# A change to a kernel

A Trainium2 kernel in raw Bass. Each change is traced through the code before it is run; then its result is given, and at the end why.

## The inputs

From the reference program:

~~~python
D_MODEL = 1024
BATCH = 1
SEQ = 128
DEPTH = 2
DEC_BATCH = 1
DEC_SEQ = 512
PAST_LEN = 128
GRID_W = 64
N_AB_LAYERS = (DEPTH + 1) // 2
N_CD_LAYERS = DEPTH // 2
MIX_WIDTH = D_MODEL
HEAD_DIM = 64
ROPE_THETA = 10000.0
RMS_EPS = 1e-6
Q_BLOCK = 128
CONV_W = 4
CONV_LEFT = 2
CONV_RIGHT = CONV_W - 1 - CONV_LEFT
LRU_WIDTH = MIX_WIDTH // 2
LRU_BLOCKS = 8
LRU_BW = LRU_WIDTH // LRU_BLOCKS
LRU_C = 8.0
DIFF_HEADS = (MIX_WIDTH // 2) // (2 * HEAD_DIM)
DIFF_QK = DIFF_HEADS * 2 * HEAD_DIM
DIFF_V = DIFF_HEADS * 2 * HEAD_DIM
IN_AB = 2 * LRU_WIDTH + 2 * DIFF_QK + DIFF_V
DELTA_HEADS = 4
DELTA_DK = (MIX_WIDTH // 2) // DELTA_HEADS
DELTA_DV = DELTA_DK
DELTA_WIDTH = DELTA_HEADS * DELTA_DV
DELTA_CONV_CH = 2 * DELTA_HEADS * DELTA_DK + DELTA_WIDTH
DELTA_CHUNK = 64
GQA_HEADS = (MIX_WIDTH // 2) // HEAD_DIM
GQA_KV_HEADS = 2
GQA_GROUP = GQA_HEADS // GQA_KV_HEADS
GQA_WIDTH = GQA_HEADS * HEAD_DIM
N_EXPERTS = 16
EC_CAPACITY_FACTOR = 2
EXPERT_FF = D_MODEL // 2
~~~

The reference program's inputs, by name, type and shape:

~~~text
x_prompt: float32 [1, 128, 1024]
x_sample: float32 [1, 512, 1024]
state_lru: float32 [1, 1, 2, 512]
cache_diff_k: float32 [1, 1, 128, 4, 2, 64]
cache_diff_v: float32 [1, 1, 128, 4, 128]
state_delta: float32 [1, 1, 2, 4, 128, 128]
cache_gqa_k: float32 [1, 1, 128, 2, 64]
cache_gqa_v: float32 [1, 1, 128, 2, 64]
c: float32 [1, 1024]
c_ctx: float32 [1024]
norm1_g: float32 [2, 1024]
norm2_g: float32 [2, 1024]
w_mod: float32 [2, 1024, 6144]
b_mod: float32 [2, 6144]
w_in_ab: float32 [1, 1024, 2560]
lru_conv_w: float32 [1, 4, 512]
lru_conv_b: float32 [1, 512]
lru_wa: float32 [1, 2, 8, 64, 64]
lru_ba: float32 [1, 2, 512]
lru_wi: float32 [1, 2, 8, 64, 64]
lru_bi: float32 [1, 2, 512]
lru_lam: float32 [1, 2, 512]
diff_q_gain: float32 [1, 64]
diff_k_gain: float32 [1, 64]
diff_lam: float32 [1, 4, 64]
diff_sub_gain: float32 [1, 128]
w_in_cd: float32 [1, 1024, 2832]
delta_conv_w: float32 [1, 4, 1536]
delta_a_log: float32 [1, 2, 4]
delta_dt_bias: float32 [1, 2, 4]
delta_norm_g: float32 [1, 128]
gqa_q_gain: float32 [1, 64]
gqa_k_gain: float32 [1, 64]
w_out: float32 [2, 1024, 1024]
router_w: float32 [2, 1024, 16]
exp_w1: float32 [2, 16, 1024, 512]
exp_w3: float32 [2, 16, 1024, 512]
exp_w2: float32 [2, 16, 512, 1024]
~~~

## The kernel

This version passes the check below. Parts that the changes do not touch are left out, as marked.

~~~python
from contextlib import ExitStack
import concourse.bass as bass
from concourse import mybir
F32 = mybir.dt.float32
U32 = mybir.dt.uint32
ACT = mybir.ActivationFunctionType
ALU = mybir.AluOpType
AX_X = mybir.AxisListType.X
P = 128
D = 1024
KD = D // P
NS, NP = 512, 128
T = NS + NP
NT = T // P
ST = NS // P
HD = 64
PADW = NS + NP + 6
PS0, PP0 = 2, NS + 5
UW = PADW - 3
UP0 = NS + 3
NE, CAPS, CAPP = 16, 64, 16
CAP = CAPS + CAPP
FF = 512
FT = FF // P
# ... lines 25 to 28 left out
WHOLE = ("ident", "ones", "cum0", "cum1", "block")
BLOCKS = ["ident", "neg0", "neg1"] + [f"level{e}{s}" for e in range(2) for s in range(6)]
# ... lines 31 to 35 left out
    def add(self, name, pair=None):
# ... lines 37 to 49 left out
def build(nc, io, outs):
    with ExitStack() as ctx:
# ... lines 52 to 54 left out
        def S(name):
            if name not in sems:
                sems[name] = ctx.enter_context(nc.semaphore("s_" + name))
            return sems[name]
# ... lines 59 to 80 left out
        strips = sb("strips", [P, NE])
        sm = sb("sm", [P, 640])
        AR = 23480
        arena = sb("arena", [P, AR])
        C = {n: cst[:, i, :] for i, n in enumerate(WHOLE)}
        C64 = {n: cst64[:, i, :] for i, n in enumerate(BLOCKS)}
        ident, ones = C["ident"], C["ones"]
        def ar(off, *shape):
            n = 1
            for x in shape:
                n *= x
            assert off + n <= AR, (off, n)
            v = arena[:, off:off + n]
            if len(shape) == 2:
                v = v.rearrange("p (a b) -> p a b", b=shape[1])
            elif len(shape) == 3:
                v = v.rearrange("p (a b c) -> p a b c", b=shape[1], c=shape[2])
            return v
# ... lines 99 to 106 left out
        hs = sm[:, 0:8]
        nlam = sm[:, 8:9]
        hba, hbi = sm[:, 16:24], sm[:, 24:32]
        spt = sm[:, 32:112]
        stl = sm[:, 112:120]
        smx = sm[:, 120:160]
# ... lines 113 to 116 left out
        ssq = sm[:, 160:200]
        sps = sm[:, 200:208]
        anl = sm[:, 208:216]
# ... lines 120 to 130 left out
        def filled(eng, name):
            pair, n = units.of[name]
            eng.wait_ge(pair_full[pair], n)
            return PSUM[:, pair, :]
        def release(ins, name):
            ins.then_inc(pair_free[units.of[name][0]], 1)
        def emptied(eng, name):
            pair, n = units.of[name]
            eng.wait_ge(pair_free[pair], n)
# ... lines 140 to 175 left out
        for l in range(2):
# ... lines 177 to 183 left out
            for s in range(6):
                slot_uses[s] += NE // 2
# ... lines 186 to 222 left out
        def setup_late_dma(act):
# ... lines 224 to 237 left out
            for l in range(2):
                act.dma_start(wr[:, l, :, 0:NE], io["router_w"][l].rearrange("(k p) e -> p k e", p=P)).then_inc(q, 16)
        wg = ar(10000, 16, P).rearrange("p (q c) m -> p q c m", c=4)
        def setup_gates_dma(act):
            q = S("late_here")
            for r in range(2):
                for i, w in enumerate(("lru_wa", "lru_wi")):
                    for half in range(2):
                        src = io[w][0, r].rearrange("(t h) c d -> h c t d", h=2)[half]
                        act.dma_start(wg[64 * half:64 * half + 64, 2 * r + i, :, 64 * half:64 * half + 64],
                                      src).then_inc(q, 16)
        LATE_ALL = 16 * (19 + 8)
        def setup_pe(pe):
            pe.wait_ge(S("cols_here"), 16 * 3)
            ps = take(pe, "cols")
            pe.transpose(ps[:, 0:P], ar(6000, 128), ident)
            finish(pe.transpose(ps[:, 512:628], ar(6200, 128)[0:116, :], ident[0:116, 0:116]), "cols")
# ... lines 255 to 257 left out
        def keep_busy(pe, ps, n):
            for _ in range(n):
                pe.matmul(ps[:, 0:512], ident, cst[:, 0:4, :].rearrange("p a b -> p (a b)"), start=True, stop=True)
        def flip_in_pe(pe, tag):
            for k in range(KD):
                ps = take(pe, (tag, k))
                for t in range(NT):
                    last = pe.transpose(ps[:, t * P:t * P + P], rows[:, t, k * P:k * P + P], ident)
                finish(last, (tag, k))
        def mark(v):
            return v.memset(smx[:, 36:37], 0.0)
        def copy(eng, dst, src):
            return eng.activation(dst, src, ACT.Copy) if eng is nc.scalar else eng.tensor_copy(dst, src)
        def flip_in_read(eng, tag, part):
            for k in range(part, KD, 2):
                release(copy(eng, xT[:, k, :], filled(eng, (tag, k))[:, 0:T]), (tag, k))
# ... lines 274 to 288 left out
        negl = sm[:, 216:224]
# ... lines 290 to 303 left out
        def setup_dve(v, step):
# ... lines 305 to 310 left out
            release(v.tensor_copy(cA[:, :], ps[:, 0:P]), "cols")
            v.tensor_reduce(strips[:, :], ident.rearrange("p (q r) -> p r q", r=32)[:, 0:NE, :], AX_X, ALU.add)
            flip_in_read(v, "x_in", 1)
        def setup_late_dve(v, step):
# ... lines 315 to 327 left out
            step(v.tensor_tensor(sps[:, 4:5], sps[:, 3:4], sps[:, 2:3], ALU.subtract))
# ... lines 329 to 332 left out
        def setup_pool(g):
            g.wait_ge(S("zeroed"), 1)
            filled(g, ("mod_rows", 3))
            for half, tiles in enumerate((slice(0, 2), slice(2, NT))):
# ... lines 337 to 340 left out
        modsum = sm[:, 616:624]
# ... lines 342 to 356 left out
        def mod_turn_pe(pe, i, pair=None):
# ... lines 358 to 360 left out
            for f in range(4):
                last = pe.transpose(ps[:, f * P:f * P + P], mrow[i % 2][:, f * P:f * P + P], ident)
            finish(last, u)
        def mod_act(act, i):
# ... lines 365 to 367 left out
            release(copy(act, mrow[i % 2], filled(act, u)[:, 0:512]), u)
# ... lines 369 to 380 left out
        def late_mod_turn(pe, i, row):
# ... lines 382 to 384 left out
            for f in range(4):
                last = pe.transpose(ps[:, f * P:f * P + P], row[:, f * P:f * P + P], ident)
# ... lines 387 to 392 left out
        def late_mod_dve(v, step, i):
            u = ("late_turn", i)
            mod_sums(v, step, i, b_filled(v, u))
            b_release(mark(v), u)
        def mod_sums(v, step, i, ps):
            _, l, m, h = all_mods[i]
            c0 = 8 * m + 4 * h
# ... lines 400 to 402 left out
            b = cA[:, 32 + 48 * l + c0:32 + 48 * l + c0 + 4].unsqueeze(2).broadcast_to((P, 4, 2))
            step(v.tensor_tensor(modt[:, l, c0:c0 + 4, :], sums, b, ALU.add))
# ... lines 405 to 410 left out
        def mod_keep_act(act, i):
            u = ("mod", i)
            ps = filled(act, u)[:, 0:512].rearrange("p (f q r) -> p f q r", q=4, r=32)[:, :, :, 0:2]
            release(act.activation(mod_raw(i), ps, ACT.Copy), u)
        def mod_kept_dve(v, step, i):
            _, l, m, h = all_mods[i]
            emptied(v, ("mod", i))
            c0 = 8 * m + 4 * h
            sums = modsum.rearrange("p (f g) -> p f g", g=2)
            step(v.tensor_reduce(sums, mod_raw(i).rearrange("p f q r -> p f r q"), AX_X, ALU.add))
            b = cA[:, 32 + 48 * l + c0:32 + 48 * l + c0 + 4].unsqueeze(2).broadcast_to((P, 4, 2))
            step(v.tensor_tensor(modt[:, l, c0:c0 + 4, :], sums, b, ALU.add))
# ... lines 423 to 427 left out
        def mod_dve(v, step, i):
            _, l, m, h = all_mods[i]
            u = ("mod", i)
            c0 = 8 * m + 4 * h
# ... lines 432 to 436 left out
            b = cA[:, 32 + 48 * l + c0:32 + 48 * l + c0 + 4].unsqueeze(2).broadcast_to((P, 4, 2))
            if i == 0:
                emptied(v, "cols")
            release(v.tensor_tensor(modt[:, l, c0:c0 + 4, :], sums, b, ALU.add), u)
# ... lines 441 to 453 left out
        seg = ((0, NS), (NS, T))
# ... lines 455 to 467 left out
        root5 = sm[:, 9:14]
        diag5 = ar(20000, T)
        def norm_spread_pe(pe, l, n):
# ... lines 471 to 473 left out
            pe.matmul(ps[:, 0:NS], ones, diag5[:, 0:NS], start=True, stop=True)
            finish(pe.matmul(ps[:, NS:T], ones, diag5[:, NS:T], start=True, stop=True), u)
        def norm_spread_act(act, l, n):
            u = ("nrb", l, n)
            release(copy(act, rstd, filled(act, u)[:, 0:T]), u)
# ... lines 479 to 501 left out
        def norm_root_act(act, l, n):
            ps = filled(act, ("nrm", l, n))
            release(act.activation(root5, ps[:, 0:NT], ACT.Sqrt, scale=1.0 / D, bias=1e-6), ("nrm", l, n))
            if (l, n) == (0, 1):
                mod_act(act, 14)
        def norm_shift_act(act, l, n):
            for k in H_ACT:
                normed(act, l, n, k)
                for g in range(2):
                    a, b = seg[g]
# ... lines 512 to 520 left out
        def norm_rstd_dve(v, step, l, n):
            emptied(v, ("nrm", l, n))
            step(v.reciprocal(root5, root5))
            v.tensor_tensor(diag5.rearrange("p (t c) -> p t c", c=P), ident.unsqueeze(1).broadcast_to((P, NT, P)),
                            root5.unsqueeze(2).broadcast_to((P, NT, P)), ALU.mult).then_inc(S("n_diag"), 1)
        def norm_scale_dve(v, l, n):
            def shifted(k):
                normed(v, l, n, k)
                for g in range(2):
                    a, b = seg[g]
# ... lines 531 to 543 left out
        def proj_T_one(pe, l, c, f):
# ... lines 545 to 549 left out
            if l == 0 and c == 0 and f == 0:
                for k in range(KD):
                    h_here(pe, l, 0, k)
                    pe.matmul(ps[:, 0:NS], lhs(k), hT[:, k, 0:NS], start=(k == 0), stop=(k == KD - 1))
                    last = pe.matmul(ps[:, NS:T], lhs(k), hT[:, k, NS:T], start=(k == 0), stop=(k == KD - 1))
                finish(last, u)
                return
            mmk(pe, ps[:, 0:NS], lhs, lambda k: hT[:, k, 0:NS])
            finish(mmk(pe, ps[:, NS:T], lhs, lambda k: hT[:, k, NS:T]), u)
# ... lines 559 to 583 left out
        def read_T_one(eng, l, c, dst, f, padded):
            u = ("pT", l, c, f)
            ps = filled(eng, u)
            if padded:
                copy(eng, dst[:, f, PS0:PS0 + NS], ps[:, 0:NS]).then_inc(S("pad_evac" + str(f % 2)), 1)
                release(copy(eng, dst[:, f, PP0:PP0 + NP], ps[:, NS:T]), u)
            else:
                release(copy(eng, dst[:, f, :], ps[:, 0:T]), u)
# ... lines 592 to 595 left out
        def read_R_one(eng, l, c, dst, tp):
# ... lines 597 to 600 left out
            release(copy(eng, dst[:, 2 * tp:2 * tp + m, :], ps.rearrange("p (a b) -> p a b", a=2)[:, 0:m, 0:n]), u)
# ... lines 602 to 609 left out
        def pads_dve(v, step, pad):
            step(v.memset(pad[:, :, 0:2], 0.0))
            step(v.memset(pad[:, :, PS0 + NS:PP0], 0.0))
            step(v.memset(pad[:, :, PADW - 1:PADW], 0.0))
        def conv_dve(v, step, out, src, w, b):
            if b is None:
                step(v.tensor_scalar(out, src[:, 0:UW], w(0), None, ALU.mult))
            else:
                step(v.tensor_scalar(out, src[:, 0:UW], w(0), b, ALU.mult, ALU.add))
            for tap in range(1, 4):
                ins = v.scalar_tensor_tensor(out=out, in0=src[:, tap:tap + UW], scalar=w(tap), in1=out,
# ... lines 621 to 624 left out
        def gates_pe(pe, i):
# ... lines 626 to 629 left out
            for q in (2 * (i % 2), 2 * (i % 2) + 1):
                u = ("gate", ct, q)
                ps = take(pe, u)
                pe.matmul(ps[:, 0:NS], wg[:, q, ct, :], uT[:, ct, 0:NS], start=True, stop=True)
                finish(pe.matmul(ps[:, NS:UW], wg[:, q, ct, :], uT[:, ct, NS:UW], start=True, stop=True), u)
        def lru_gates_act(act, step, i):
# ... lines 636 to 642 left out
            release(act.activation(tr, filled(act, ("gate", ct, 2 * d))[:, 0:UW], ACT.Tanh, scale=0.5,
                                   bias=hba[:, c8:c8 + 1]), ("gate", ct, 2 * d))
            release(act.activation(ti, filled(act, ("gate", ct, 2 * d + 1))[:, 0:UW], ACT.Tanh, scale=0.5,
# ... lines 646 to 796 left out
        def lru_scan_dve(v, step, j):
# ... lines 798 to 803 left out
            r = slice(None, None, 1 if d == 0 else -1)
            step(v.tensor_tensor_scan(h[:, 0:NS][:, r], a[:, 0:NS][:, r], ti[:, 0:NS][:, r],
# ... lines 806 to 811 left out
            if d == 1:
                step(v.tensor_tensor(uT[:, ct, 0:NS], hfb[0][:, 0:NS], hfb[1][:, 0:NS], ALU.add))
                step(v.tensor_tensor(uT[:, ct, NS:T], hfb[0][:, UP0:UW], hfb[1][:, UP0:UW], ALU.add))
        pscr = ar(19728, NT * 8, HD)
        oscr = ar(19728, 512)
        def rope_dve(v, step, x, nh, scr):
# ... lines 818 to 821 left out
            for t in range(ST):
# ... lines 823 to 828 left out
                v.tensor_tensor(x1[:, t], a, b, ALU.subtract)
# ... lines 830 to 840 left out
        def hn_act(act, src, scr, eps_scale, ss):
            hn_count[0] += 1
            k = hn_count[0]
            act.activation(scr, src, ACT.Square).then_inc(S("hn_sq"), 1)
# ... lines 845 to 864 left out
        def o_apply(v, step, x, rs, gain, gate_rows=None):
            x4 = x.rearrange("p (h d) -> p h d", d=P)
            step(v.tensor_tensor(x4, x4, rs.unsqueeze(2).broadcast_to((P, 4, P)), ALU.mult))
            ins = v.tensor_tensor(x4, x4, gain.unsqueeze(1).broadcast_to((P, 4, P)), ALU.mult)
            if gate_rows is not None:
                step(ins)
                ins = v.tensor_tensor(x, x, gate_rows, ALU.mult)
# ... lines 872 to 879 left out
        def diff_act(act, step):
            act.wait_ge(S("y_first"), 4)
            for h in range(4):
                release(copy(act, kT[:, h, :], filled(act, ("kT", h))[:, 0:768]), ("kT", h))
            def exps(i, c):
# ... lines 885 to 889 left out
                release(act.activation(pb[i % 2][:, c, 0:n], filled(act, u)[:, 0:n], ACT.Exp,
                                       bias=nmax(i, c), accum_out=psum_of(i, c)), u)
            def dy_read(t):
                u = ("dyT", t)
                release(copy(act, hT[:, 4:8, t * P:t * P + P],
                             filled(act, u)[:, 0:512].rearrange("p (h c) -> p h c", c=P)), u)
            def turned(i):
# ... lines 897 to 900 left out
                release(copy(act, aT[i % 2][:, 0:n], filled(act, u)[:, 0:n]), u)
            for i in range(len(ITS) + 4):
                if i < len(ITS):
                    exps(i, 0)
                if 0 <= i - 2 < len(ITS):
                    turned(i - 2)
# ... lines 907 to 924 left out
        def diff_rows_dve(v, step, j):
# ... lines 926 to 930 left out
            mark(v).then_inc(S(("dq_done", "cache_k_ready")[j]), 1)
            rope_dve(v, step, x[:, 0:ST], 8, ar(2584, 2048))
            if j:
                mark(v).then_inc(S("qk_rows"), 1)
        def diff_dve(v, step):
# ... lines 936 to 938 left out
            for h in range(4):
                release(v.tensor_copy(qT[:, h, :], filled(v, ("qT", h))[:, 0:T]), ("qT", h))
# ... lines 941 to 955 left out
            def rows_out(i):
                t, h = ITS[i]
                release(v.tensor_scalar(osb[:, t, h * P:h * P + P], filled(v, ("do", i))[:, 0:P], rsum(i), None,
# ... lines 959 to 981 left out
        def diff_pe(pe):
# ... lines 983 to 986 left out
            for h in range(4):
                u = ("kT", h)
                ps = take(pe, u)
                c = slice(h * P, h * P + P)
                pe.transpose(ps[:, 0:P], dk_c[:, c], ident)
                for t in range(NT):
                    last = pe.transpose(ps[:, (t + 1) * P:(t + 2) * P], kr[:, t, c], ident)
# ... lines 994 to 996 left out
                for t in range(NT):
                    last = pe.transpose(ps[:, t * P:t * P + P], qr[:, t, c], ident)
# ... lines 999 to 1025 left out
            def dy_turn(t):
# ... lines 1027 to 1029 left out
                for h in range(4):
                    last = pe.transpose(ps[:, h * P:h * P + P], osb[:, t, h * P:h * P + P], ident)
                finish(last, u)
            def turn(i):
# ... lines 1034 to 1036 left out
                for j in range(NT if ITS[i][0] < ST else 1):
                    last = pe.transpose(ps[:, j * P:j * P + P], pb[i % 2][:, 0, j * P:j * P + P], ident)
# ... lines 1039 to 1041 left out
            for i in range(len(ITS) + 3):
                if i < len(ITS):
                    scores(i, 0)
                if 0 <= i - 2 < len(ITS):
                    turn(i - 2)
                if i < 2:
                    keep_busy(pe, PSUM[:, 2, :], 3 if i == 0 else 2)
                if i < len(ITS):
                    scores(i, 1)
                if 0 <= i - 3 < len(ITS):
                    rows(i - 3)
            keep_busy(pe, bank_of(7), 3)
            for t in range(NT):
                dy_turn(t)
        def layer0_outputs(g):
            g.wait_ge(S("cache_k_ready"), 1)
            g.dma_start(outs["new_cache_diff_k"].rearrange("a b t h c d -> t (a b h c d)"), kr[:, ST, :])\
                .then_inc(S("caches"), 16)
            for tp in range(3):
                emptied(g, ("pR", 0, 4, tp))
            g.dma_start(outs["new_cache_diff_v"].rearrange("a b t h d -> t (a b h d)"), vr[:, ST, :])\
                .then_inc(S("caches"), 16)
            g.wait_ge(S("y_first"), 4)
            with nc.allow_non_contiguous_dma(reason="a small state"):
                g.dma_start(outs["new_state_lru"][0, 0].rearrange("r (c p) -> p (r c)", p=P), stl)\
                    .then_inc(S("caches"), 16)
        def out_pe(pe, l):
            if l == 0:
                pe.wait_ge(S("y_here"), 4)
                for t in range(NT):
                    emptied(pe, ("dyT", t))
            else:
                layer1_ready(pe)
            for c in range(2):
                w = arrived(pe, ("out", l, c, 0))
                for f in range(4):
                    u = ("out", l, 4 * c + f)
                    ps = take(pe, u)
                    lhs = lambda k: w[:, k, f * P:f * P + P]
                    mmk(pe, ps[:, 0:NS], lhs, lambda k: hT[:, k, 0:NS])
                    finish(mmk(pe, ps[:, NS:T], lhs, lambda k: hT[:, k, NS:T]), u)
                chunk_last["out", l, c, 0] = u
        def add_gated(v, l, m, k, ps, u):
            a, b = seg[0]
            v.scalar_tensor_tensor(out=xT[:, k, a:b], in0=ps[:, a:b], scalar=modt[:, l, 8 * m + k, 0:1],
                                   in1=xT[:, k, a:b], op0=ALU.mult, op1=ALU.add).then_inc(S("x_half"), 1)
            a, b = seg[1]
            release(v.scalar_tensor_tensor(out=xT[:, k, a:b], in0=ps[:, a:b], scalar=modt[:, l, 8 * m + k, 1:2],
                                           in1=xT[:, k, a:b], op0=ALU.mult, op1=ALU.add), u)
        def residual_dve(v, step, l, kind):
            nl, nn = (l, 1) if kind == "out" else (l + 1, 0)
            for k in range(KD):
                u = (kind, l, k)
                add_gated(v, l, 2 if kind == "out" else 5, k, filled(v, u), u)
                if k >= 2 and kind == "out":
                    norm_add(v, nl, nn, k - 1)
# ... lines 1098 to 1109 stand in the diff
        hrow = ar(12800, NT, D)
        rows_m = ar(12800, NT, D)
        xrow = ar(12800, NT, D)
        grow = ar(17920, D)
        def route_pe(pe, l):
            u = ("logit", l)
            ps = take(pe, u)
            if l == 0:
                mod_rows_pe(pe, 15)
            else:
                keep_busy(pe, ps, 2)
            for k in range(KD):
                h_here(pe, l, 1, k)
                out = ps[32 * (k % 4):32 * (k % 4) + 32, :]
                pe.matmul(out[:, 0:NS], wr[:, l, k, :], hT[:, k, 0:NS], start=(k < 4), stop=(k >= 4))
                last = pe.matmul(out[:, NS:T], wr[:, l, k, :], hT[:, k, NS:T], start=(k < 4), stop=(k >= 4))
            finish(last, u)
            for t in range(NT):
                u = ("hr", l, t)
                ps = take(pe, u)
                for k in range(KD):
                    last = pe.transpose(ps[:, k * P:k * P + P], hT[:, k, t * P:t * P + P], ident)
                finish(last, u)
                if t == 0:
                    emptied(pe, ("logit", l))
                    u = ("lrow", l)
                    ps = take(pe, u)
                    for j in range(NT):
                        last = pe.matmul(ps[:, NE * j:NE * j + NE], logits4[:, j * P:j * P + P], strips[:, :],
                                         start=True, stop=True)
                    finish(last, u)
            if l == 0:
                mod_turn_pe(pe, 14)
                mod_turn_pe(pe, 15)
                mod_rows_pe(pe, 16)
            pe.wait_ge(S("aff"), l + 1)
# ... lines 1146 to 1152 stand in the diff
                    u = ("xr", t)
                    ps = take(pe, u)
                    for k in range(KD):
                        last = pe.transpose(ps[:, k * P:k * P + P], xT[:, k, t * P:t * P + P], ident)
                    finish(last, u)
            if l == 1:
                pe.wait_ge(S("x_half"), 24)
                for k in range(4, KD):
                    emptied(pe, ("out", 1, k))
                residual_rows((0, 1, 2))
            if l == 0:
                for i in range(17, 20):
                    mod_rows_pe(pe, i)
                    mod_turn_pe(pe, i - 1)
                mod_turn_pe(pe, 19)
# ... lines 1168 to 1177 stand in the diff
        def beside_first_pe(pe, l):
            if l == 0:
                return
            for g in range(2):
                u = ("grow", g)
                ps = take(pe, u, 1 + g)
                for k in range(KD):
                    col = modt[:, 1, 40 + k, g:g + 1].broadcast_to((P, P))
                    last = pe.matmul(ps[:, k * P:k * P + P], col, ident, start=True, stop=True)
                finish(last, u)
        def beside_first_act(act, l):
            if l == 0:
                return
            for g in range(2):
                u = ("grow", g)
                r = (slice(0, CAPS), slice(CAPS, CAP))[g]
                release(copy(act, grow[r], filled(act, u)[r]), u)
        def route_act(act, step, l):
            if l == 0:
                mod_act(act, 15)
            act.activation(sps[:, 6:7], sps[:, 0:1], ACT.Exp)
            for t in range(NT):
                u = ("hr", l, t)
                release(copy(act, hrow[:, t, :], filled(act, u)), u)
                if t == 0:
                    act.wait_ge(S("lg_sub"), l + 1)
                    act.activation(lg, lg, ACT.Exp).then_inc(S("lg_exp"), 1)
            if l == 0:
                mod_keep_act(act, 14)
                mod_keep_act(act, 15)
                for i in range(16, 20):
                    mod_act(act, i)
                    if i > 16:
                        mod_keep_act(act, i - 1)
                mod_keep_act(act, 19)
            if l == 1:
                act.wait_ge(S("h_stored"), 32)
                for t in range(NT):
                    u = ("xr", t)
                    release(copy(act, xrow[:, t, :], filled(act, u)), u)
# ... lines 1218 to 1251 stand in the diff
            g.dma_start(DR["h", l].rearrange("(t p) d -> p t d", p=P), hrow).then_inc(S("h_stored"), 16)
        xe = [hflat[0:CAP, 1024 * i:1024 * i + 1024] for i in range(2)]
        ye = [hflat[0:CAP, 2048 + 1024 * i:3072 + 1024 * i] for i in range(2)]
        xeT = [ar(20000 + 640 * i, 2, 4 * CAP) for i in range(2)]
        hid = [ar(21280 + 320 * i, FT, CAP) for i in range(2)]
        slu = [hflat[:, 4096 + 320 * i:4416 + 320 * i].rearrange("p (f t) -> p f t", f=FT) for i in range(2)]
        PER = (1, 1, 2, 1)
        lin = [PSUM[:, 1, 0:FT * CAP].rearrange("p (f t) -> p f t", f=FT),
               PSUM[:, 2, :].rearrange("p (h b) -> p h b", h=2)[:, :, 0:2 * CAP].rearrange("p h (f t) -> p h f t", f=2)]
        lin_of = lambda j, f: lin[1][:, f // 2, f % 2, :] if j else lin[0][:, f, :]
        def moe_pe(pe, l):
            while units.next % 4:
                u = ("skip", l, units.next)
                take(pe, u)
                units.uses[units.of[u][0]] -= 1
            base = list(units.uses)
            moe_base[l] = base
            def take_at(pair, i, n):
                pe.wait_ge(pair_free[pair], i * PER[pair] + (base[pair] + n))
            def gather_T(i, par):
                pe.wait_ge(S(f"gathered{par}"), (i - par) * 8 + (16 + 128 * l))
                take_at(0, i, 0)
                ps = PSUM[:, 0, :]
                for k in range(KD):
                    o = 512 * (k // 4) + CAP * (k % 4)
                    last = pe.transpose(ps[:, o:o + CAP], xe[par][:, k::KD], ident[0:CAP, 0:CAP])
                last.then_inc(pair_full[0], 1)
            def expert(i, par, nxt):
                s = 3 - 3 * par
                w1, w3 = (slots[s + j].rearrange("p (k n) -> p k n", n=FF) for j in range(2))
                w2 = slots[s + 2].rearrange("p (k n) -> p k n", n=D)
                pe.wait_ge(pair_free[0], i + (base[0] + 1))
                for j, w in enumerate((w1, w3)):
                    pe.wait_ge(w_here[s + j], (i - par) * 8 + 16 * (slot_of["exp", l, s + j] + 1))
                    take_at(1 + j, i, 0)
                    for f in range(FT):
                        for k in range(KD):
                            rhs = xeT[par][:, k // 4, CAP * (k % 4):CAP * (k % 4) + CAP]
                            for c in range(0, P, 64):
                                last = pe.matmul(lin_of(j, f)[c:c + 64, :], w[:, k, f * P + c:f * P + c + 64], rhs,
                                                 start=(k == 0), stop=(k == KD - 1))
                        if f == FT - 1 or (j, f) == (1, 1):
                            last.then_inc(pair_full[1 + j], 1)
                if nxt is not None:
                    gather_T(nxt, 1 - par)
                pe.wait_ge(w_here[s + 2], (i - par) * 8 + 16 * (slot_of["exp", l, s + 2] + 1))
                take_at(3, i, 0)
                for f0, f1 in ((0, 2), (2, FT)):
                    pe.wait_ge(pair_free[2], i * 2 + (base[2] + f1 // 2))
                    for half in range(2):
                        for f in range(f0, f1):
                            last = pe.matmul(PSUM[0:CAP, 3, 512 * half:512 * half + 512], hid[par][:, f, :],
                                             w2[:, f, 512 * half:512 * half + 512], start=(f == 0), stop=(f == FT - 1))
                last.then_inc(pair_full[3], 1)
            take_at(0, 0, 0)
# ... lines 1307 to 1310 left out
            with pe.Fori(0, NE // 2 - 1) as i:
                expert(i * 2, 0, i * 2 + 1)
                expert(i * 2 + 1, 1, i * 2 + 2)
            expert(NE - 2, 0, NE - 1)
            expert(NE - 1, 1, None)
            for pair in range(4):
                units.uses[pair] = base[pair] + NE * PER[pair]
        def moe_act_run(act, l):
            base = moe_base[l]
            def xt(i, par):
                act.wait_ge(pair_full[0], i + (base[0] + 1))
                ps = PSUM[:, 0, :].rearrange("p (a b) -> p a b", a=2)[:, :, 0:4 * CAP]
                act.activation(xeT[par], ps, ACT.Copy).then_inc(pair_free[0], 1)
            def expert(i, par, nxt):
                act.wait_ge(pair_full[1], i + (base[1] + 1))
                act.activation(slu[par], lin[0], ACT.Silu).then_inc(pair_free[1], 1)
                if nxt is not None:
                    xt(nxt, 1 - par)
                if l == 1:
                    return
                act.wait_ge(pair_full[3], i + (base[3] + 1))
                act.wait_ge(S(f"y_room{par}"), (i - par) * 8 + 16)
                act.activation(ye[par][:, 0:512], PSUM[0:CAP, 3, 0:512], ACT.Copy, scale=gateT[:, bass.ds(i, 1)])\
                    .then_inc(S("y_low"), 1)
            emptied(act, ("gi", l))
            xt(0, 0)
            beside_first_act(act, l)
            with act.Fori(0, NE // 2 - 1) as i:
                expert(i * 2, 0, i * 2 + 1)
                expert(i * 2 + 1, 1, i * 2 + 2)
            expert(NE - 2, 0, NE - 1)
            expert(NE - 1, 1, None)
        def moe_dve(v, step, l):
            base = moe_base[l]
            def expert(i, par):
                v.wait_ge(pair_free[1], i + (base[1] + 1))
                for h in range(2):
                    f = slice(2 * h, 2 * h + 2)
                    v.wait_ge(pair_full[2], i * 2 + (base[2] + h + 1))
                    v.tensor_tensor(hid[par][:, f, :], slu[par][:, f, :], lin[1][:, h], ALU.mult)\
                        .then_inc(pair_free[2], 1)
                v.wait_ge(pair_full[3], i + (base[3] + 1))
                if l == 1:
                    v.wait_ge(S(f"out_room{par}"), (i - par) * 16 + 16)
                    v.scalar_tensor_tensor(out=ye[par], in0=PSUM[0:CAP, 3, :], scalar=gateT[:, bass.ds(i, 1)],
                                           in1=grow[0:CAP], op0=ALU.mult, op1=ALU.mult).then_inc(pair_free[3], 1)
                    return
                v.wait_ge(S("y_low"), i + 1)
                v.tensor_scalar(ye[par][:, 512:1024], PSUM[0:CAP, 3, 512:1024], gateT[:, bass.ds(i, 1)], None,
                                ALU.mult).then_inc(pair_free[3], 1)
            emptied(v, ("gi", l))
            if l == 0:
                for i in range(14, 20):
                    mod_kept_dve(v, step, i)
            if l == 1:
                for g in range(2):
                    emptied(v, ("grow", g))
            with v.Fori(0, NE // 2) as i:
                expert(i * 2, 0)
# ... lines 1370 to 1376 stand in the diff
                if e >= 2:
                    g.wait_ge(pair_full[0], base[0] + e - 1)
                g.indirect_dma_start(xe[e % 2], None, DR["h", l], off(e)).then_inc(S(f"gathered{e % 2}"), 16)
            for e in range(3):
                gather(e)
            if l == 1:
                for t in range(NT):
                    emptied(g, ("xr", t))
                g.dma_start(outs["y_sample"][0].rearrange("(t p) d -> p t d", p=P), xrow[:, 0:ST, :])\
                    .then_inc(S("out_room0"), 16)
                g.dma_start(outs["y_prompt"][0], xrow[:, ST, :]).then_inc(S("out_room1"), 16)
            for e in range(NE):
                if e + 3 < NE:
                    gather(e + 3)
                g.wait_ge(pair_free[3], base[3] + e + 1)
                if l == 1:
                    if e:
                        g.wait_ge(S(f"out_room{(e - 1) % 2}"), 32 * ((e - 1) // 2 + 1) + 16)
                    else:
                        g.wait_ge(S("out_room0"), 16)
                        g.wait_ge(S("out_room1"), 16)
                    room = S(f"out_room{e % 2}")
                    g.indirect_dma_start(outs["y_sample"][0], bass.IndirectOffsetOnAxis(ap=idxT[0:CAPS, e:e + 1], axis=0),
                                         ye[e % 2][0:CAPS], None, compute_op=ALU.add).then_inc(room, 16)
                    g.indirect_dma_start(outs["y_prompt"][0],
                                         bass.IndirectOffsetOnAxis(ap=idx_p[:, e:e + 1], axis=0),
                                         ye[e % 2][CAPS:CAP], None, compute_op=ALU.add).then_inc(room, 16)
                    continue
                if e:
                    g.wait_ge(S(f"y_room{(e - 1) % 2}"), 16 * ((e - 1) // 2 + 1) + 16)
                g.indirect_dma_start(DR["m"], off(e), ye[e % 2], None, compute_op=ALU.add)\
                    .then_inc(S(f"y_room{e % 2}"), 16)
        def read_by_now(sp, c):
            u = chunk_last[c]
            (b_filled if u[0] == "late" else filled)(sp, u)
        def load_stream(sp):
            for c, s, prev in loads:
                if c[0] != "experts":
                    if prev is not None:
                        if prev[0] == "experts":
                            l = prev[1]
                            sp.wait_ge(pair_full[1 + s], moe_base[l][1 + s] + NE * PER[1 + s])
                        else:
                            read_by_now(sp, prev)
                    if c == chunks[0][1]:
                        sp.wait_ge(S("x_here"), 16 * NT)
                    if c == chunks[1][1]:
                        sp.wait_ge(S("m_quarter3"), 16)
                    src, n = chunk_src(c)
                    sp.dma_start(chunk(c), src.rearrange("(k p) n -> p k n", p=P)).then_inc(w_here[s], 16)
                    if c == ins[0][0]:
                        setup_late_dma(sp)
                        sp.wait_ge(S("zeroed"), 2)
                        setup_gates_dma(sp)
                    if c == wouts[c[1]][1]:
                        filled(sp, ("dyT", ST) if c[1] == 0 else ("cyT", 3))
# ... lines 1433 to 1437 left out
        def load_expert(sp, l, i, par, j, wait):
# ... lines 1439 to 1444 left out
            if j == 2:
                dst, src = slots[s].rearrange("p (k n) -> p k n", n=D), w[:, bass.ds(i * FT, FT), :]
            else:
                dst, src = slots[s].unsqueeze(1), w[:, bass.ds(i, 1), :]
            sp.dma_start(dst, src).then_inc(w_here[s], 16)
        def experts_stream(sp, l, prev):
# ... lines 1451 to 1454 left out
            with sp.Fori(1, NE // 2) as i:
# ... lines 1456 to 1458 left out
        def gather_sum_act(act, l):
            for par in range(2):
                act.wait_ge(S(f"y_room{par}"), 16 + 128)
            for pair in range(4):
                act.wait_ge(pair_free[pair], moe_base[l][pair] + NE * PER[pair])
# ... lines 1464 to 1470 left out
        def sum_pe(pe, l):
# ... lines 1472 to 1474 left out
            for k in range(KD + 3):
                if k < KD:
# ... lines 1477 to 1480 left out
                    for t in range(NT):
                        last = pe.transpose(ps[:, t * P:t * P + P], rows_m[:, t, k * P:k * P + P], ident)
# ... lines 1483 to 1490 left out
        def outputs_sp(sp, n_out):
            for par in range(2):
                sp.wait_ge(S(f"out_room{par}"), 16 + 32 * NE // 2)
# ... lines 1494 to 1530 left out
        beta = sm[:, 256:296]
        gdec = sm[:, 296:336]
        gsm = sm[:, 336:496]
        eG = sm[:, 496:536]
        eGL = sm[:, 536:576]
        bG = sm[:, 576:616]
        alog_dtb = sm[:, 624:640]
# ... lines 1538 to 1554 left out
        def gqa_act(act, step):
            for g in range(4):
                release(copy(act, gqT[:, g, :], filled(act, ("gqT", g))[:, 0:T]), ("gqT", g))
            def exps(j, e):
# ... lines 1559 to 1567 left out
                release(act.activation(gp[j % 2][:, e, 0:n], filled(act, u)[:, 0:n], ACT.Exp, bias=nmax(j, e),
                                       accum_out=psum_of(j, e)), u)
            def turned(j):
# ... lines 1571 to 1574 left out
                release(copy(act, gaT[j % 2][:, 0:n], filled(act, u)[:, 256:256 + n]), u)
            for i in range(len(GP) + 2):
                if 0 <= i - 2 < len(GP):
                    turned(i - 2)
# ... lines 1579 to 1581 left out
        def decay_dve(v, step):
# ... lines 1583 to 1586 left out
            for x in range(2):
                for c, r in enumerate((slice(0, CK), slice(CK, P))):
# ... lines 1589 to 1596 left out
            for c, r in enumerate((slice(0, CK), slice(CK, P))):
# ... lines 1598 to 1611 left out
        def gqa_rows_dve(v, step, j):
            rs = ar(20888, 2048)
            if j == 1:
                hn_dve(v, step, 3, zq, gscr, ssq, 8, HD, gqg)
                mark(v).then_inc(S("gq_done"), 1)
# ... lines 1617 to 1619 left out
            mark(v).then_inc(S("cache_k_ready"), 1)
# ... lines 1621 to 1626 left out
            mark(v).then_inc(S("qk_rows"), 1)
        def gqa_dve(v, step):
            for n in range(2):
                release(v.tensor_copy(gkT[:, n, :], filled(v, ("gkT", n))[:, 0:768]), ("gkT", n))
# ... lines 1631 to 1670 left out
        def gqa_pe(pe):
            pe.wait_ge(S("qk_rows"), 2)
            pe.wait_ge(S("gqa_cache"), 32)
            for g in range(4):
                u = ("gqT", g)
                ps = take(pe, u)
                for t in range(NT):
                    last = pe.transpose(ps[:, t * P:t * P + P], z2[:, t, 16 + g * P:16 + g * P + P], ident)
                finish(last, u)
            for n in range(2):
                u = ("gkT", n)
                ps = take(pe, u)
                pe.transpose(ps[:, 0:P], cdup[:, n * P:n * P + P], ident)
                for t in range(NT):
                    last = pe.transpose(ps[:, (t + 1) * P:(t + 2) * P], kdup[:, t, n * P:n * P + P], ident)
# ... lines 1686 to 1692 left out
            def scores(j, e):
# ... lines 1694 to 1696 left out
                r = slice(64 * e, 64 * e + 64)
# ... lines 1698 to 1703 left out
            def turn(j, e):
# ... lines 1705 to 1708 left out
                for b in range(nk):
# ... lines 1710 to 1713 left out
                    ins = pe.transpose(out, gp[j % 2][:, e, b * P:b * P + P], ident)
# ... lines 1715 to 1753 left out
        HALF = [slice(0, CK), slice(CK, P)]
# ... lines 1755 to 1797 left out
        def conv_pe(pe):
            for ct in range(12):
# ... lines 1800 to 1803 left out
                for m in range(NT):
                    out = ps[:, m * P:m * P + P]
                    if m < ST:
                        for h, r in enumerate(HALF):
                            o = P * (m if h == 0 else 3 - m) + CK * h
                            last = pe.matmul(out[r], c[:, o:o + CK], ident, start=True, stop=True)
                    else:
                        last = pe.transpose(out, c[:, UP0:UP0 + P], ident)
                finish(last, u)
        def conv_read(eng, ct):
# ... lines 1814 to 1817 left out
            release(copy(eng, dst, filled(eng, u)[:, 0:T].rearrange("p (t c) -> p t c", c=P)), u)
        def read_gate(eng, part):
            for tp in range(3):
                if (tp + 3) % 2 == part:
                    u = ("pR", 1, 3, tp)
                    ps = filled(eng, u)
                    if tp == 2:
                        release(copy(eng, gate[:, ST, :], ps[:, 0:512]), u)
# ... lines 1826 to 1832 left out
                    release(ins, u)
        def heads4(x):
            return x.rearrange("p t (h d) -> p t h d", d=P)
        def dec_sums(pe, ps, j):
            pe.matmul(heads64(ps[:, 0:256]), C["block"], a64(j), start=True, stop=False)
            return pe.matmul(heads64(ps[:, 0:256]), ident, scal(neg_g, j, CK), start=False, stop=True)
# ... lines 1839 to 1852 left out
        def delta_pe(pe):
# ... lines 1854 to 1856 left out
            def kq(m):
                pe.wait_ge(S("dn_rows"), 1 if m in (0, 3) else 2)
                for u, x, b in ((("kT", m), dk, 1), (("qT", m), dq, 3)):
                    ps = b_take(pe, u, b)
                    for h in range(4):
                        last = pe.transpose(ps[:, h * P:h * P + P], x[:, m, h * P:h * P + P], ident)
# ... lines 1863 to 1878 left out
            def qd(j):
# ... lines 1880 to 1882 left out
                for h in range(4):
                    last = pe.transpose(ps[:, h * P:h * P + P], qe(j)[:, h, :], ident)
                b_finish(last, u)
            def am(j):
# ... lines 1887 to 1891 left out
                for h in range(4):
                    for r, other in (HALF, HALF[::-1]):
                        pe.matmul(ps[other, CK * h:CK * h + CK], C64["ident"][r, :], am64(j)[r, h, :],
                                  start=True, stop=True)
                        last = pe.matmul(pt[r, CK * h:CK * h + CK], am64(j)[r, h, :], C64["ident"][r, :],
# ... lines 1897 to 2033 left out
            for b in range(4):
                u = ("cyT", b)
                ps = take(pe, u)
                for m in range(NT):
# ... lines 2038 to 2041 left out
                    last = pe.transpose(out, oacc[:, m, b * P:b * P + P], swap if m in (2, 3) else ident)
# ... lines 2043 to 2055 left out
        def delta_act(act, step):
# ... lines 2057 to 2139 left out
            for b in range(4):
                release(copy(act, hT[:, b, :], filled(act, ("cyT", b))[:, 0:T]), ("cyT", b))
        def diag(v, j):
            v.tensor_tensor(a64(j), over_heads(C64["ident"]), scal(gsm, j, CK), ALU.mult).then_inc(S("dl_diag"), 1)
        def dec_read(v, step, j):
            e, u = j % 2, ("dec", j)
            ps = heads64((filled if j < 2 else b_filled)(v, u)[:, 0:256])
            step(v.tensor_tensor(a64(j), over_heads(C64[f"neg{e}"]), ps, ALU.subtract))
            (release if j < 2 else b_release)(v.tensor_tensor(qk64(j), ps, over_heads(C64[f"neg{1 - e}"]), ALU.add), u)
        def decay_sums_dve(v, step):
            mark(v).then_inc(S("dl_g"), 1)
            ps = filled(v, "G")
            step(v.tensor_copy(gsm[:, 0:120], ps[:, 0:120]))
            release(v.tensor_copy(gsm[:, 120:160], ps[:, 592:632]), "G")
            emptied(v, "G")
            v.tensor_tensor(eGL, gsm[:, 40:80], gsm[:, 0:40], ALU.subtract).then_inc(S("dl_gsm"), 1)
# ... lines 2156 to 2162 left out
        def delta_dve(v, step):
            for ct in range(8):
                conv_read(v, ct)
            for c in range(2):
                step(v.tensor_copy(swap[:, CK * c:CK * c + CK], ident[:, CK - CK * c:P - CK * c]))
# ... lines 2168 to 2175 left out
            def unit_rows(tiles):
# ... lines 2177 to 2181 left out
                mark(v).then_inc(S("dn_rows"), 1)
# ... lines 2183 to 2195 left out
            def x_first(j):
# ... lines 2197 to 2201 left out
                one = C64["ident"].unsqueeze(1).unsqueeze(1).broadcast_to((P, 2, 4, CK))
                b_release(v.tensor_tensor(x, one, two_of64(j % 2), ALU.subtract), ut)
                b_emptied(v, ut)
            def x_next(j, s):
                ut = ("xT", j, s)
                b_filled(v, ut)
                if s < 5:
                    x = xxt(j).rearrange("p (k x) -> p k x", k=2)
                    b_release(v.tensor_tensor(x, x, two_of(j % 2), ALU.subtract), ut)
                else:
                    x = xxt(j)[:, 256:512]
                    b_release(v.tensor_tensor(x, x, two_of(j % 2)[:, 1, :], ALU.subtract), ut)
                b_emptied(v, ut)
            def values_new(j):
# ... lines 2216 to 2219 left out
                b_release(v.tensor_tensor(u_all(j), u_all(j), ps, ALU.subtract), u)
# ... lines 2221 to 2502 left out
def layout(inputs):
# ... lines 2504 to 2512 left out
    t = np.arange(NS)
# ... lines 2514 to 2524 left out
def program(nc, arrays):
    io = {k: nc.dram_tensor("in_" + k, v.shape, F32, kind="ExternalInput").ap() for k, v in arrays.items()}
# ... lines 2527 to 2536 left out
~~~

## The check

Each version is built for the chip and then run in the instruction-level simulator with its race detector on. The run must end, and the outputs must be finite and agree with the reference within bounds. A version can fail by a data race, a semaphore race, a deadlock, NaN or inf, wrong values, a read of memory that it has not written, or a refusal by the build. The simulator fills memory that was never written with NaN and refuses most reads of bytes that still belong to an earlier tile.

## Change 1, to the kernel above

~~~diff
--- before.py
+++ after.py
@@ -1098,12 +1098,15 @@
             if kind == "out":
                 norm_add(v, nl, nn, KD - 1)
             v.wait_ge(S("x_half"), 8 * (2 * l + (1 if kind == "out" else 2)))
-        lg = ar(18700, NT, NE)
+        lgp = ar(18620, NT, 32)
+        lg = lgp[:, :, 0:NE]
         logits4 = ar(18800, T)
-        affT = logits4[0:NE, :]
-        g16 = ar(19500, CAP)[0:NE, :]
-        i16 = ar(19600, CAP)[0:NE, :].bitcast(U32)
-        i16f = ar(19700, CAP)[0:NE, :]
+        aff = logits4[0:96, 0:256]
+        best, best_i, best_f = ar(19500, CAPS)[0:96, :], ar(19600, CAPS)[0:96, :].bitcast(U32), ar(19700, CAPS)[0:96, :]
+        turned, turned_f = (ar(19800 + CAPS * i, CAPS)[0:96, :] for i in range(2))
+        half_ge, half_d = ar(19300, NE)[0:CAPS, :], ar(19316, NE)[0:CAPS, :]
+        low_half = ar(19332, 32)
+        first_of = sm[0:96, 224:225]
         gateT = ar(19968, NE)[0:CAP, :]
         idxT = ar(19984, NE)[0:CAP, :].bitcast(U32)
         idx_p = ar(19900, NE)[0:CAPP, :].bitcast(U32)
@@ -1146,7 +1149,8 @@
             u = ("affT", l)
             ps = take(pe, u)
             for t in range(NT):
-                last = pe.transpose(ps[0:NE, t * P:t * P + P], lg[:, t, :], ident)
+                q, c = t // 2, P * (t % 2)
+                last = pe.matmul(ps[32 * q:32 * q + 32, c:c + P], lgp[:, t, :], ident, start=True, stop=True)
             finish(last, u)
             def residual_rows(tiles):
                 for t in tiles:
@@ -1168,10 +1172,15 @@
             pe.wait_ge(S("top"), l + 1)
             u = ("gi", l)
             ps = take(pe, u)
-            pe.transpose(ps[0:CAP, 0:16], g16, ident[0:NE, 0:NE])
-            last = pe.transpose(ps[0:CAP, 16:32], i16f, ident[0:NE, 0:NE])
+            pick = lambda out, src, r: pe.matmul(out, src, ident[r:r + 32, r:r + NE], start=True, stop=True)
+            pick(ps[0:CAPS, 16:32], best_f[0:32], 0)
+            pick(ps[0:CAPS, 48:64], turned_f[32:64], 32)
+            pick(ps[CAPS:96, 16:32], best_f[64:96, 0:32], 64)
             if l == 1:
-                last = pe.transpose(ps[0:CAPP, 32:48], i16f[:, CAPS:CAP], ident[0:NE, 0:NE])
+                pick(ps[0:32, 64:80], best_f[64:96, 0:32], 64)
+            pick(ps[0:CAPS, 0:16], best[0:32], 0)
+            pick(ps[0:CAPS, 32:48], turned[32:64], 32)
+            last = pick(ps[CAPS:96, 0:16], best[64:96, 0:32], 64)
             finish(last, u)
             if l == 1:
                 residual_rows((3, 4))
@@ -1218,34 +1227,49 @@
         def route_dve(v, step, l):
             u = ("logit", l)
             release(v.tensor_copy(logits4, filled(v, u)[:, 0:T]), u)
+            v.memset(lgp[:, :, NE:32], 0.0)
+            if l == 0:
+                for q in range(3):
+                    v.memset(first_of[32 * q:32 * q + 32], 256.0 * q)
             u = ("lrow", l)
             ps = filled(v, u)[:, 0:80].rearrange("p (t e) -> p t e", e=NE)
             step(v.tensor_reduce(smx[:, 0:5], ps, AX_X, ALU.max))
             release(v.tensor_tensor(lg, ps, smx[:, 0:5].unsqueeze(2).broadcast_to((P, NT, NE)), ALU.subtract), u)
             emptied(v, u)
             mark(v).then_inc(S("lg_sub"), 1)
+            v.memset(aff[64:96, P:256], -1.0)
             v.wait_ge(S("lg_exp"), l + 1)
             step(v.tensor_reduce(smx[:, 5:10], lg, AX_X, ALU.add))
             step(v.reciprocal(smx[:, 5:10], smx[:, 5:10]))
             v.tensor_tensor(lg, lg, smx[:, 5:10].unsqueeze(2).broadcast_to((P, NT, NE)), ALU.mult)\
                 .then_inc(S("aff"), 1)
             u = ("affT", l)
-            release(v.tensor_copy(affT, filled(v, u)[0:NE, 0:T]), u)
+            ps = filled(v, u)
+            step(v.tensor_copy(aff[0:64], ps[0:64, 0:256]))
+            release(v.tensor_copy(aff[64:96, 0:P], ps[64:96, 0:P]), u)
             emptied(v, u)
-            for (a, b), c0, rounds in ((seg[0], 0, CAPS // 8), (seg[1], CAPS, CAPP // 8)):
-                for r in range(rounds):
-                    c = slice(c0 + 8 * r, c0 + 8 * r + 8)
-                    step(v.max(g16[:, c], affT[:, a:b]))
-                    step(v.max_index(i16[:, c], g16[:, c], affT[:, a:b]))
-                    step(v.match_replace(affT[:, a:b], g16[:, c], affT[:, a:b], -1.0))
-            step(v.tensor_copy(i16f, i16))
-            v.tensor_scalar(i16f[:, CAPS:CAP], i16f[:, CAPS:CAP], float(NS), None, ALU.add).then_inc(S("top"), 1)
+            for r in range(CAPS // 8):
+                c = slice(8 * r, 8 * r + 8)
+                step(v.max(best[:, c], aff))
+                step(v.max_index(best_i[:, c], best[:, c], aff))
+                step(v.match_replace(aff, best[:, c], aff, -1.0))
+            v.tensor_copy(turned[32:64], best[32:64, ::-1])
+            step(v.tensor_copy(best_f, best_i))
+            v.tensor_scalar(turned_f[32:64], best_f[32:64, ::-1], first_of[32:64], None, ALU.add)
+            step(v.tensor_scalar(best_f, best_f, first_of, None, ALU.add))
+            mark(v).then_inc(S("top"), 1)
             u = ("gi", l)
             ps = filled(v, u)
-            step(v.tensor_copy(gateT, ps[0:CAP, 0:16]))
+            step(v.tensor_copy(low_half[0:CAPS], ps[0:CAPS, 0:32]))
+            v.tensor_tensor(half_ge, low_half[0:CAPS, 0:16], ps[0:CAPS, 32:48], ALU.is_ge)
+            step(v.tensor_tensor(half_d, low_half[0:CAPS, 16:32], ps[0:CAPS, 48:64], ALU.subtract))
+            step(v.tensor_tensor(half_d, half_d, half_ge, ALU.mult))
+            step(v.tensor_tensor(idxT[0:CAPS], half_d, ps[0:CAPS, 48:64], ALU.add))
+            v.tensor_copy(idxT[CAPS:CAP], ps[CAPS:CAP, 16:32]).then_inc(S("picked"), 1)
             if l == 1:
-                step(v.tensor_scalar(idx_p, ps[0:CAPP, 32:48], float(-NS), None, ALU.add))
-            release(v.tensor_copy(idxT, ps[0:CAP, 16:32]), u)
+                step(v.tensor_scalar(idx_p, ps[0:CAPP, 64:80], float(-NS), None, ALU.add))
+            step(v.tensor_tensor(gateT[0:CAPS], low_half[0:CAPS, 0:16], ps[0:CAPS, 32:48], ALU.max))
+            release(v.tensor_copy(gateT[CAPS:CAP], ps[CAPS:CAP, 0:16]), u)
         def route_pool(g, l):
             for t in range(NT):
                 emptied(g, ("hr", l, t))
@@ -1370,7 +1394,7 @@
                 expert(i * 2 + 1, 1)
         def moe_pool(g, l):
             base = moe_base[l]
-            emptied(g, ("gi", l))
+            g.wait_ge(S("picked"), l + 1)
             g.wait_ge(S("h_stored"), 16 * (l + 1))
             off = lambda e: bass.IndirectOffsetOnAxis(ap=idxT[:, e:e + 1], axis=0)
             def gather(e):
~~~

### Trace

1. Hunks in order.
 - Buffers: `lgp` at arena 18620..18780 with `lg` its first 16 of 32 columns. `aff` is `logits4[0:96, 0:256]`. `best`, `best_i`, `best_f` are at 19500, 19600, 19700, 64 columns each, and `turned`, `turned_f` at 19800 and 19864. `half_ge`, `half_d`, `low_half` are at 19300, 19316, 19332. `first_of` is `sm[0:96, 224:225]`.
 - `affT` unit: five matmuls replace five transposes, output in quadrants 0, 1, 2, columns 0..255.
 - `gi` unit: six picks (seven at l=1) replace two or three transposes, columns 0..79.
 - `route_dve`: memsets, eight top-8 rounds instead of ten, a merge of two halves, and semaphore `picked`.
 - `moe_pool`: `emptied(g, ("gi", l))` becomes `g.wait_ge(S("picked"), l + 1)`.

2. Do the new arena ranges overlap something live? `logits4` is 18800..19440, so `aff` and the three `half`/`low` buffers lie inside it. `logits4` is last read by the `lrow` matmuls, and the vector queue passes `filled(v, u)` for `lrow` before it memsets `aff`. `turned_f` is 19864..19928 and `idx_p` 19900..19916: columns cross, but `turned_f` is touched only on partitions 32..63 and `idx_p` only on 0..15. `gateT` starts at 19968. `grow` is 17920..18944, over `lgp` and part of `aff`. It is written at l=1 only after `emptied(act, ("gi", l))`, which follows every read of both.

3. What held 18620..18700 earlier, and does anything else use `sm` column 224? `negl` ends at 224 and `beta` starts at 256. Lines 113 to 116 and 120 to 130 are left out, and `first_of`, written only at l=0, must survive to l=1. No printed line touches the column.

4. `affT` by hand. t=0: q=0, columns 0..127. t=1: q=0, columns 128..255. t=2: q=1, column 0. t=3: q=1, column 128. t=4: q=2, rows 64..95, columns 0..127. Each is `lgp[:, t, :]`, K=128 and M=32, against `ident`, which gives the transpose. The second `start=True` in a quadrant clears accumulate bits, not data (the Trainium skill, PSUM page), so t=0 survives t=1. Stationary columns 16..31 were zeroed by `v.memset(lgp[:, :, NE:32], 0.0)`, earlier on the queue that later increments `aff`; stepped instructions lie between.

5. Is all of `aff` defined before `v.max(best[:, c], aff)`? Rows 0..63 take 256 columns from PSUM, rows 64..95 take columns 0..127, and the memset fills 128..255 with -1. All 96 x 256 are written, and `emptied(v, u)` awaits the last copy. Rows 16..31, 48..63 and 80..95 are zeros. Ties there may give odd indices, but they are integers turned into finite floats.

6. Rounds: r=0 fills columns 0..7, r=4 fills 32..39, r=7 fills 56..63. Each of the three operations is stepped. Prompt rows have 128 candidates for 64 picks, so the -1 filler is never needed. Only their first 16 columns matter.

7. The merge: `turned` is half two's list reversed. For descending lists A and B, max(A[i], B[63-i]) over i=0..63 is the top 64 of the union. For i=0 it is max(A[0], B[63]), for i=63 max(A[63], B[0]). The set is right though not sorted; consumers pair gate and index by the same row, so order is free.

8. Index offsets: `first_of` is 0, 256, 512 by quadrant. `turned_f` reads raw `best_f` plus 256, and only afterwards is `best_f` raised in place. The first read and the in-place write have no wait between them. Could the write overtake the read? Vector is a strict FIFO engine (the Trainium skill, TensorE page), and the read streams first; the hazard the vector page warns of is read-after-write. The in-place add also does not touch `turned_f`. `step(v.tensor_copy(best_f, best_i))` covers the true dependence.

9. `gi` picks. `pick` gives src.T times a selector from `ident[r:r+32, r:r+NE]`: K=32, output [M, 16]. Rows 16..31 of each block meet zero weights and are finite. Operands share start partitions: 0/0, 32/32, 64/64. Written: partitions 0..63, columns 0..63; partitions 64..95, columns 0..31; at l=1 also partitions 0..31, columns 64..79. Reads of `ps[0:64, 0:64]`, `ps[64:80, 0:32]` and `ps[0:16, 64:80]` are all inside that.

10. The picks use row tiles 0, 32 and 64 and land in one bank: `best_f[0:32]` and then `turned_f[32:64]` both write partitions 0..63. Is that a bank conflict? The Trainium skill's PSUM page says that TensorE writes from different row tiles into one bank and quadrant can collide on silicon, at 4 or more columns; here there are 16. All run on one queue with no wait between. The outputs are disjoint columns, so no byte is raced. Whether the simulator's detector models this single-engine case is not shown by any printed line. This stays open as the chief risk.

11. Vector operand legality after `gi`: `half_ge`, `half_d`, `idxT[0:CAPS]` and `gateT[0:CAPS]` each take one SBUF and one PSUM tensor, within the one-PSUM-input rule. `low_half` is copied and stepped first. No instruction has two SBUF tensors in different quadrants: `half_d` and `half_ge` both start at 0. `half_ge` is unstepped, but the following `step` on `half_d` comes after it in FIFO order, before the product. `idxT` = (a-b)*ge+b is an exact small integer. Prompt indices are 512..639, and `idx_p` subtracts 512.

12. Does `picked` cover what Pool reads? It sits on the copy of `idxT[CAPS:CAP]`, after the stepped write of `idxT[0:CAPS]`. It rises once per layer, to 1 and 2, matching `l + 1`. `gateT` is not read by Pool. `idx_p` comes after `picked`, yet scatters wait `pair_free[3]`, incremented by vector expert work later in its queue. Gathers write `xe` in `hflat`; `h_stored` follows `emptied(g, ("hr", l, t))`, hence every transpose of `hT`.

13. Deadlock: PE waits `top`, incremented by `mark(v)` without needing `gi`. `gi` is released by the final `gateT` copy, so ACT and the vector queue proceed. No cycle appears.

14. Weighing: the data flow, coverage and waits close. The riskiest new access is Pool's earlier read of `idxT`, closed by `.then_inc(S("picked"), 1)` after the stepped first part. The row-tile sharing of a bank in step 10 is a real silicon hazard, but no printed line shows the check reports it; a conflict report would be the first failure if it does. The column at 224 is a lesser unknown. The forecast is a pass with that reserve.

Verdict before the run: it passes the check (chance of passing: 64 in 100).

### Result

The version failed with a data race.

~~~text
RaceCondition: Single-core race (core 0)
WRITE(arena) without proper synchronization with prior op READ(arena) which is DVE instruction #486, but this WRITE is only synchronized with DVE instructions through #485.
Prior Instruction I-9381 : DVE TensorScalarPtr wait:S[s_dve_step]>=226 out=[dt.float32@arena_set+771224:[[23480, 32], [1, 64]]] in=[dt.float32@arena_set+771123:[[23480, 32], [-1, 64]], dt.float32@sm_set+20704:[[640, 32], [1, 1]]] op0=AluOpType.add reverse0=False op1=AluOpType.bypass reverse1=False apply_transpose=False is_tensor_scalar_addr=False is_scalar_tensor_tensor=False is_tensor_tensor_scan=False negate_second_output=False 
Current Instruction I-9382 : DVE TensorScalarPtr out=[dt.float32@arena_set+19700:[[23480, 96], [1, 64]]] in=[dt.float32@arena_set+19700:[[23480, 96], [1, 64]], dt.float32@sm_set+224:[[640, 96], [1, 1]]] op0=AluOpType.add reverse0=False op1=AluOpType.bypass reverse1=False apply_transpose=False is_tensor_scalar_addr=False is_scalar_tensor_tensor=False is_tensor_tensor_scan=False negate_second_output=False  update:S[s_dve_step]++1
~~~

## Trying a fix

The prior READ is DVE #486, I-9381: it reads `best_f[32:64, ::-1]` (771123 is partition 32, column 19763, walked backwards) and writes `turned_f` at column 19864. The WRITE is I-9382, the in-place `first_of` add on `best_f`, at 19700 over 96 partitions. I-9381 waits for `s_dve_step` 226, the `best_f` copy, but carries no increment, so I-9382 is ordered only through #485. Step 8 weighed this pair and took queue order as enough; the check demands a completion wait. The change's unstepped `v.tensor_scalar(turned_f[32:64], ...)` set it off. A repair can make the add wait for that read; `step` on the reader does so and keeps the merge. The unstepped `turned` copy and `half_ge` compare are each followed by a stepped instruction before anything depends on them.

~~~diff
--- before.py
+++ after.py
@@ -1256,5 +1256,5 @@
             v.tensor_copy(turned[32:64], best[32:64, ::-1])
             step(v.tensor_copy(best_f, best_i))
-            v.tensor_scalar(turned_f[32:64], best_f[32:64, ::-1], first_of[32:64], None, ALU.add)
+            step(v.tensor_scalar(turned_f[32:64], best_f[32:64, ::-1], first_of[32:64], None, ALU.add))
             step(v.tensor_scalar(best_f, best_f, first_of, None, ALU.add))
             mark(v).then_inc(S("top"), 1)
~~~

With `step`, the read of `best_f` raises `s_dve_step` and the in-place add waits for it, so the reported pair is ordered. One more increment and wait on the vector queue adds no cross-engine dependence. What the first fault may hide lies later: the row tiles of the `gi` picks in one bank, Pool's earlier start on `picked`, and layer 1's reuse of the buffers. Their printed waits close, so a pass is likely. Chance of passing: 80 in 100.

The patched version failed with a data race.

~~~text
PsumBankConflict: PSUM bank conflict (core 0): PE WRITE(pairs) and the earlier PE WRITE(pairs) both use PSUM bank 4, partitions 0-31, and nothing orders them: the earlier instruction is PE instruction #1086 and engine PE is only synchronized with PE instructions through #1077. PSUM collision: two Tensor Engine matmuls from different row tiles (stationary operands at SBUF partitions 0 and 32, tiling mode 32x64) write the same PSUM bank quadrant (partitions 0-63 and 0-63) without ordering. The PE array runs different row tiles of one tiling mode concurrently; on trn2 this is NRT error 1004 (PSUM_COLLISION) at 4 or more fp32 columns per matmul and silently wrong sums at 1-2 columns. Order the two with a semaphore wait, or put them on different banks. (neuron-cc's scheduler fences such pairs, in a pass concourse does not run; Tile serializes the accesses to each PSUM bank.)
[cut]
~~~

### A second try, on top of the first

The first fault is gone; another that it hid now shows. The message, cut at its end, names two PE writes to bank 4, partitions 0-63, from row tiles 0 and 32. These fit the picks: `best_f[0:32]` fills `ps[0:CAPS, 16:32]`, then `turned_f[32:64]` fills columns 48..63 with no wait between. Step 10 left this open; disjoint columns do not help. `best` and `turned` repeat the pair, and at l=1 the pick into `ps[0:32, 64:80]` brings row tile 64 into quadrant 0. A repair can order them or use one row tile. Contracting all 96 rows from partition 0 gives every pick the same row tile, and the `ident` columns still select the block. It needs `turned` and `turned_f` on all 96 partitions. Separate banks would not serve with a bank for each row tile: three row tiles meet in quadrant 0 at l=1, and this unit has two banks.

~~~diff
--- before.py
+++ after.py
@@ -1173,13 +1173,13 @@
             u = ("gi", l)
             ps = take(pe, u)
-            pick = lambda out, src, r: pe.matmul(out, src, ident[r:r + 32, r:r + NE], start=True, stop=True)
-            pick(ps[0:CAPS, 16:32], best_f[0:32], 0)
-            pick(ps[0:CAPS, 48:64], turned_f[32:64], 32)
-            pick(ps[CAPS:96, 16:32], best_f[64:96, 0:32], 64)
+            pick = lambda out, src, r: pe.matmul(out, src, ident[0:96, r:r + NE], start=True, stop=True)
+            pick(ps[0:CAPS, 16:32], best_f, 0)
+            pick(ps[0:CAPS, 48:64], turned_f, 32)
+            pick(ps[CAPS:96, 16:32], best_f[:, 0:32], 64)
             if l == 1:
-                pick(ps[0:32, 64:80], best_f[64:96, 0:32], 64)
-            pick(ps[0:CAPS, 0:16], best[0:32], 0)
-            pick(ps[0:CAPS, 32:48], turned[32:64], 32)
-            last = pick(ps[CAPS:96, 0:16], best[64:96, 0:32], 64)
+                pick(ps[0:32, 64:80], best_f[:, 0:32], 64)
+            pick(ps[0:CAPS, 0:16], best, 0)
+            pick(ps[0:CAPS, 32:48], turned, 32)
+            last = pick(ps[CAPS:96, 0:16], best[:, 0:32], 64)
             finish(last, u)
             if l == 1:
@@ -1254,7 +1254,7 @@
                 step(v.max_index(best_i[:, c], best[:, c], aff))
                 step(v.match_replace(aff, best[:, c], aff, -1.0))
-            v.tensor_copy(turned[32:64], best[32:64, ::-1])
+            v.tensor_copy(turned, best[:, ::-1])
             step(v.tensor_copy(best_f, best_i))
-            step(v.tensor_scalar(turned_f[32:64], best_f[32:64, ::-1], first_of[32:64], None, ALU.add))
+            step(v.tensor_scalar(turned_f, best_f[:, ::-1], first_of, None, ALU.add))
             step(v.tensor_scalar(best_f, best_f, first_of, None, ALU.add))
             mark(v).then_inc(S("top"), 1)
~~~

All picks now start at partition 0 and span 96 rows, so no two of them use different row tiles. Unselected rows are written, finite and weighted by zero, so values stand. `turned_f` now shares bytes with `idx_p` on partitions 0..15, but `idx_p` is written after `filled(v, u)` for `gi`, when the picks have read. New risks are an unseen tenant of columns 19800..19927 and a later fault in the gathers or the merge. Chance of passing: 79 in 100.

The patched version passed the check.

The pass confirms the `step` and the one row tile together; the 96-row hunk was not run alone, nor the patched version on a chip. The patch removes both reports, the second by giving up the row-tile concurrency of the picks. The body of `step` is left out; the message shows its counter `s_dve_step` in the reader's wait and in the add's update. Try 1's "Their printed waits close" is false of the picks: no wait stands between them. "Separate banks would not serve" holds at most for a bank to each row tile: at l=0 only row tiles 0 and 32 meet in quadrant 0, and at l=1 the pick from row tile 64 writes 32 partitions there, not 64, so it is in another tiling mode, and this unit's two banks would do.

## Why change 1 failed

First fault: by the message, a write needs synchronisation with an earlier read of the same bytes, even within DVE. Before the change the stepped copy into `i16f` was followed by its in-place add, with no other reader between.

For that pair as first written only the checker objects, by the Trainium skill's held() model on the VectorE page: the reader's first input and output start in quadrant 1, the add's in quadrant 0, so the add is held. The page calls this a model without a vendor document, and no chip was run. In the patched version both start in quadrant 0; held() no longer orders them, and the `step` does.

Second fault: by the Trainium skill's PSUM page, TensorE writes from different row tiles of one tiling mode into one bank and quadrant can collide on a chip when nothing orders them, disjoint columns or not. Before the change the transposes in `gi` all read `g16` or `i16f` from partition 0, one row tile.

The trace in hindsight. Step 8 found the first pair and closed it wrongly: "Vector is a strict FIFO engine" and "the read streams first". FIFO issue was taken as completion. The VectorE page says that a next op that is not held starts earlier, and its read-after-write warning does not clear a write after a read. The held() test was not tried, and it would not supply the checker's wait. The printed sign was the missing `step` on the reversed read directly before an in-place write of `best_f`.

Step 5 has a slip without effect: rows 80..95 of `aff` are zeros only in columns 0..127, since the memset of rows 64..95 leaves -1 in columns 128..255; the picks give those rows zero weight.

Step 10's concern was sound by the PSUM page, and the second run settled what it left open: the check does report row tiles of one engine and one tiling mode that share a bank and quadrant when nothing orders them. The first message did not show it, because the race stopped that run. Step 14's "waits close" is false of both pairs, and its forecast that a conflict report would be the first failure did not hold.

To carry over. When an added Vector instruction reads bytes that a later Vector instruction writes, look for a completion wait between the read and the write for this checker; queue order alone does not pass it. For the chip, test the pair with the held() model separately. When matmuls of one tiling mode take operands from different start partitions, compare their row tiles for each PSUM bank and quadrant; disjoint columns do not separate them, while a semaphore wait between them or different banks do.
